# A change to a kernel

A Trainium2 kernel in raw Bass. Each change is traced through the code before it is run; then its result is given, and at the end why.

## The inputs

From the reference program:

~~~python
D_MODEL = 1024
BATCH = 1
SEQ = 256
DEPTH = 2
MEM_LEN = 256
HEAD_DIM = 64
LRU_WIDTH = 256
LRU_BLOCKS = 4
LRU_BLOCK = LRU_WIDTH // LRU_BLOCKS
CONV_WIDTH = 4
LRU_C = 8.0
FOX_HEADS = 8
FOX_WIDTH = FOX_HEADS * HEAD_DIM
RET_HEADS = 4
RET_WIDTH = RET_HEADS * HEAD_DIM
MIX_WIDTH = LRU_WIDTH + FOX_WIDTH + RET_WIDTH
SPLIT_SIZES = (LRU_WIDTH, LRU_WIDTH, FOX_WIDTH, FOX_WIDTH, FOX_WIDTH, FOX_HEADS, RET_WIDTH, RET_WIDTH, RET_WIDTH, RET_WIDTH)
IN_WIDTH = sum(SPLIT_SIZES)
CROSS_HEADS = 4
CROSS_HEAD_DIM = D_MODEL // CROSS_HEADS
D_FF = ((8 * D_MODEL + 3 * 256 - 1) // (3 * 256)) * 256
Q_BLOCK = 128
RET_CHUNK = 128
ROPE_THETA = 10000.0
EPS = 1e-6
DEPTH_2 = 1
D_MIX = D_MODEL
N_HEADS = 8
N_KV_HEADS = 2
D_ATTN = N_HEADS * HEAD_DIM
D_KV = N_KV_HEADS * HEAD_DIM
WINDOW = 128
BLOCK = 128
D_GMLP = D_MIX - D_ATTN
CHUNK = 128
N_GMLP_GROUPS = 8
GMLP_GROUP_DIM = D_GMLP // N_GMLP_GROUPS
D_IN = D_ATTN + 2 * D_KV + 2 * D_GMLP
N_EXPERTS = 16
CAPACITY_FACTOR = 2
def setup_inputs(seed=0):
    out = dict(first_inputs(seed))
    for name, value in second_inputs(seed + 1).items():
        if name != "x":
            out[name + "_2"] = value
    return out
def setup_inputs(seed=0):
    import zlib
    import numpy as np
    out = dict(_drawn_inputs(seed))
    spreads = {}
    factors = {'b_rg': 8.0,
     'b_ig': 8.0,
     'post_ffn_g': 3.208,
     'b_ada_2': 6.329,
     'norm_pre_mix_2': 3.564,
     'norm_post_mix_2': 4.075,
     'sink_2': 64.0,
     'sgu_ln_g_2': 21.609,
     'sgu_ln_b_2': 200.0,
     'b_s_2': 5.673,
     'norm_out_attn_2': 5.071,
     'norm_out_gmlp_2': 5.338,
     'norm_post_ffn_2': 4.462}
    for name, (base, spread) in spreads.items():
        noise = np.random.default_rng([zlib.crc32(name.encode()), seed]).standard_normal(out[name].shape)
        drawn = base * np.exp(spread * noise) if base else spread * noise
        out[name] = __import__('jax').numpy.asarray(drawn.astype(out[name].dtype))
    for name, factor in factors.items():
        out[name] = (out[name] * factor).astype(out[name].dtype)
    return out
~~~

## The kernel

This version passes the check below. Parts that the changes do not touch are left out, as marked.

~~~python
from contextlib import ExitStack
import math
import numpy as np
import concourse.bass as bass
from concourse import mybir
F32 = mybir.dt.float32
I32 = mybir.dt.int32
F32R = mybir.dt.float32r
ALU = mybir.AluOpType
ACT = mybir.ActivationFunctionType
AX = mybir.AxisListType
EPS = 1e-6
# ... lines 13 to 48 left out
BIG = 5632
# ... lines 50 to 56 left out
    def up(self, family, *key, by=1):
        n = self.count[family] = self.count.get(family, 0) + by
        assert ((family, *key) not in self.value) if self.first else self.value[(family, *key)] == (family, n), (family, key)
        self.value[(family, *key)] = (family, n)
        return self.sem(family), by
    def step(self, family):
        self.count[family] = self.count.get(family, 0) + 1
        return self.sem(family), 1
# ... lines 65 to 68 left out
    def at(self, *name):
        family, n = self.value.get(name, (name[0], 1)) if self.first else self.value[name]
        return self.sem(family), n
# ... lines 72 to 76 left out
class Banks:
# ... lines 78 to 82 left out
    def take(self, name, hold):
        i = self.next % 4
        while i in self.held.values():
            i = (i + 1) % 4
        self.next = i + 1
        self.n[i] += 1
        self.uses[name] = (i, self.n[i])
        if hold:
            self.held[name] = i
        return i, self.n[i]
# ... lines 93 to 111 left out
class Beside:
# ... lines 113 to 116 left out
    def step(self, n=1):
        for _ in range(n):
            for jobs in self.lanes:
                if jobs:
                    try:
                        next(jobs[0])
                    except StopIteration:
                        jobs.pop(0)
    def finish(self, job):
        while any(job in jobs for jobs in self.lanes):
            self.step()
# ... lines 128 to 159 left out
def memory(nc, ctx):
    M = Memory()
    def sb(name, shape, dt=F32, at=ctx):
        return at.enter_context(nc.sbuf_tensor(name, shape, dt))
    M.PS = ctx.enter_context(nc.psum_tensor("PS", [128, 8, 512], F32))
# ... lines 165 to 167 left out
    M.SEL = sb("SEL", [128, 2, 512])
    sb("above", [128, 1024])
    C1, N1 = CN1[:, 0:NCONST + 4096], CN1[:, NCONST + 4096:NCONST + 8192]
    M.CST, M.AD = C1[:, 0:NCONST], [C1[:, NCONST + 256 * i:NCONST + 256 + 256 * i] for i in range(2)]
    J1 = C1[:, NCONST + 512:NCONST + 512 + 3584]
    M.ID = M.CST[:, 0:128]
    M.XN, M.GA = (N1[:, 2048 * i:2048 * i + 2048].rearrange("p (a b) -> p a b", a=2) for i in range(2))
    M.PP = [J1[:, 512 * i:512 + 512 * i] for i in range(3)]
    M.PQ = [J1[:, 1536 + 512 * i:2048 + 512 * i] for i in range(2)]
    M.JK = J1[:, 2560:3584]
    M.DG, M.D2, M.D3 = (M.JK[:, 256 * i:256 * i + 256] for i in range(1, 4))
    M.TEMP = [M.JK[:, 256 * i:256 * i + 256] for i in range(4)]
    M.SQ = M.JK[:, 256:768]
    M.PT = sb("PT", [128, PC["n"]])
    M.X = sb("X", [128, 2, 1024])
    M.AHEAD = sb("AHEAD", [128, 512 * AHEAD])
    M.XS0 = sb("XS0", [128, 8, 32])[:, :, :]
    M.WRG, M.FOLD = (sb(name, [128, size])[:, :] for name, size in (("WRG", 144), ("FOLD", 16)))
    M.WR = sb("WR", [128, 8, 16])
    M.T = sb("T", [128, 288])
    with ExitStack() as early:
        M.CSN = sb("CSN", [128, 4, 32], F32, early)
        M.FH, M.FL = (sb(n, [128, 64], F32R, early)[:, 0:64].rearrange("p (a b) -> p a b", a=8) for n in ("FH", "FL"))
    M.R4 = sb("R4", [128, 2, 128])
    M.WF = sb("WF", [128, 8, 8])
    M.ONE = sb("ONE", [128, 8], F32R)
    with ExitStack() as first:
        M.S = sb("S", [128, 10240], F32, first)
        M.BD = sb("BD", [128, 4, 128], F32, first)
        M.MEM = [sb(n, [128, 8, 256], F32R, first) for n in ("MEMh", "MEMl")]
        M.HT2 = sb("HT", [128, 2, 8, 256], F32R, first)
        M.HT = [M.HT2[:, i] for i in range(2)]
        M.SLOT = [sb(f"W{i}", [128, 2048], F32, first)[:, :] for i in range(NW - 1)]
        M.WH, M.WL, mx = [None, None], [None, None], [None, None]
# ... lines 202 to 207 left out
        M.MX = [Chunks(mx[0][:, i], mx[1][:, i]) for i in range(2)]
    M.XS = sb("XS", [128, 8, 512])
    sb("hidden", [128, 512])
    M.WB = sb("WB", [128, BIG * 6])
    HALF, WB = M.WB[:, BIG // 2:BIG], M.WB[:, BIG:BIG * 6]
    M.LC, M.LP = M.WF[:, :, :].rearrange("p a b -> p (a b)")[:, 0:16], M.DG
    M.HF = N1[:, 0:2048].rearrange("p (a b) -> p a b", a=8)
    M.YA = N1[:, 0:2048].rearrange("p (a b) -> p a b", a=2)
    M.W1 = N1[:, 2048:3072].rearrange("p (a b) -> p a b", a=4)
    M.SEL0, M.WIDE = ([C1[:, C_ONES + 32 * t:C_ONES + 32 * t + n] for t in range(2)] for n in (32, 128))
    M.NID = M.CSN[0:16, 0, 0:16]
    M.PLACE = [(10240 + BIG * i, 10240 + BIG * i + BIG) for i in range(5)]
    M.PLACE.insert(1, None)
    M.BIG = [WB[:, BIG * i:BIG * i + BIG] for i in range(5)]
# ... lines 222 to 224 left out
    M.HALVES = [CN1[:, 320 + BIG:320 + BIG + BIG // 2], HALF]
# ... lines 226 to 232 left out
    M.GB = view(9216, 1024)
    M.XN1 = view(7168, 2, 1024)
    M.QT, M.KT, M.V = view(0, 4, 256), view(1024, 4, 256), view(2048, 2, 512)
    M.XC, M.LY = view(3072, 2, 256), view(3584, 2, 256)
    M.A1, M.A2, M.A3, M.A4 = (view(4096 + 512 * i, 2, 256) for i in range(4))
    M.LX = view(5120, 2, 259)
    M.RQ, M.RK, M.RV, M.RG = (view(6144 + 512 * i, 2, 256) for i in range(4))
    M.QR, M.KR, M.S1 = view(8192, 2, 256), view(8704, 2, 256), view(9216, 2, 256)
    M.R1, M.R2 = (v.rearrange("p (t h f) -> p t h f", t=2, h=4) for v in (M.DG, M.D2))
    M.ZF = [v[0:8, :] for v in (M.DG, M.D2, M.D3, M.JK[:, 0:256])]
    M.CN = M.MX[0][0:72, 6, :]
    M.ANG = M.S[:, 9728:9792].rearrange("p (t f) -> p t f", t=2)
    M.TURNS = M.S[:, 9792:9856].rearrange("p (t f) -> p t f", t=2)
    M.REST = M.S[:, 9856:9984].rearrange("p (s t f) -> p s t f", s=2, t=2)
    M.CQ, M.TMP = view(0, 8, 256), view(0, 2, 1024)
    M.TMP2 = view(8192, 2, 1024)
    M.CV, M.CK = M.XN, N1[:, 2048:4096].rearrange("p (a b) -> p a b", a=8)
    M.A = [view(512 * i, 2, 256) for i in range(2)]
    M.FG, M.FU = view(1024, 2, 256), view(1536, 2, 256)
    M.AK = view(2048, 8, 128)
    M.AS = [M.AK[:, :, 32 * i:32 * i + 32] for i in range(4)]
    M.AW = [view(3072 + 2048 * i, 8, 256) for i in range(2)]
    M.K2, M.V2 = view(1024, 2, 256), view(1536, 2, 128)
    M.VG, M.UG = view(1792, 2, 512), view(2816, 2, 512)
    M.G1, M.G2 = view(3840, 2, 512), view(4864, 2, 512)
    M.WS, M.LN = view(5888, 8, 128), view(6912, 2, 512)
    M.AT, M.GM = view(7936, 2, 512), view(8960, 2, 512)
    NEW = C1[:, 320:320 + BIG]
    M.HD = [view(4096, 704)] + [NEW[:, 704 * (i % 2):704 * (i % 2) + 704] for i in range(1, 16)]
    M.HH = [view(5504, 22, 32)] + [NEW[:, 1408 + 704 * (i % 2):2112 + 704 * (i % 2)].rearrange("p (u c) -> p u c", u=22)
                                   for i in range(1, 16)]
    M.SG = [view(6912, 256)] + [NEW[:, 2816 + 256 * (i % 2):3072 + 256 * (i % 2)] for i in range(1, 16)]
    M.XK = [view(5632, 8, 128), view(6656, 6, 128)]
    M.DN = [view(8192, 2, 512)] + [NEW[:, 3328 + 1024 * (i % 2):4352 + 1024 * (i % 2)].rearrange("p (a b) -> p a b", a=2)
                                   for i in range(1, 16)]
    M.small, at = {}, 0
# ... lines 269 to 273 left out
        M.small[name] = M.T[:, at:at + n]
# ... lines 275 to 278 left out
def tensor_program(e, C):
    up, at, same, M = C.sig.up, C.sig.at, C.sig.same, C.M
    PS, HT, MX, MEM, X, S = M.PS, M.HT, M.MX, M.MEM, M.X, M.S
    beside = Beside()
    C.units.begin()
    C.banks.begin()
    def par(name, i=0, n=1):
        a = PC[name][0] + i
        return M.PT[:, a:a + n]
    def take(name, hold=False):
        i, k = C.banks.take(name, hold)
        if k > 1:
            e.wait_ge(C.sig.sem(f"bank{i}"), k - 1)
        return PS[:, 4 + i, :]
# ... lines 293 to 301 left out
    def mm(o, l, r, start, stop):
        return e.matmul(o, l, r, start=start, stop=stop, skip_group_check=True)
# ... lines 304 to 307 left out
    def unit(name, l, kind, n, off=0, halves=False):
        m = C.units.add(name, l, kind, n, off)
        i = m % 2
        e.wait_ge(*(at("low", m, "half") if halves else at("low", m)))
# ... lines 312 to 315 left out
    def proj_normed(name, l, n, to, norm):
        m, u = unit(name, l, "cols", n)
        ps = two(take(to, hold=True))
        for k in range(8):
            e.wait_ge(*at("hi", norm, k))
# ... lines 321 to 333 left out
    def proj_first(name, l, n, to, norm):
        m = C.units.add(name, l, "cols", n, 0)
        u = [x[m % 2][:, :].rearrange("p (a b) -> p a b", a=8) for x in (M.WH, M.WL)]
        ps = two(take(to, hold=True))
        for k in range(8):
            if k % 4 == 0:
                e.wait_ge(*(at("high_rest") if k else at("high", m)))
            e.wait_ge(*at("hi", norm, k))
# ... lines 342 to 344 left out
        for k in range(8):
            if k % 4 == 0:
                e.wait_ge(*(at("low", m) if k else at("low", m, "half")))
# ... lines 348 to 357 left out
    def proj_t(name, l, n, src, to, off=0, norm=None, halves=False):
        m, u = unit(name, l, "cols", n, off, halves)
        ps = two(take(to, hold=True))
        for j in range(2):
            for k in range(8):
                if norm and j == 0:
                    e.wait_ge(*at("biased_low", k))
                if halves and j == 0 and k == 4:
                    e.wait_ge(*at("low", m))
                ins = mm3(ps[:, j, :], part(u, slice(None), k, slice(128 * j, 128 * j + 128)), part(src, slice(None), k),
                          k == 0, k == 7)
            if j:
                ins.then_inc(*up("unit", m))
            beside.step()
        drop(to)
        same(("full", *to), ("unit", m))
    def halves_normed(name, l, n, to, b, norm):
        m, u = unit(name, l, "cols", n)
        ps = [given((*to, j), b + j) for j in range(2)]
        for k in range(8):
            e.wait_ge(*at("hi", norm, k))
# ... lines 379 to 406 left out
        ps = two(take(to, hold=True))
# ... lines 408 to 451 left out
    def busy(name, n, by=M.CST[:, 0:256]):
        use = ("busy", *name)
        ps = take(use)
        for _ in range(n):
            ins = mm(ps[:, 0:256], M.ID, by, True, True)
        ins.then_inc(*C.freed(*use))
# ... lines 458 to 498 left out
        ps, acc, ones = given(("ada", n), 3 - BASE[i // 12]), products(i, M), M.CST[:, C_ONES:C_ONES + 128]
# ... lines 500 to 508 left out
    def mixer(l):
# ... lines 510 to 521 left out
        def recurrence():
# ... lines 523 to 526 left out
            for g in range(2):
                ps = two(take(("gate", l, g)))
# ... lines 529 to 531 left out
                yield
            for _ in range(6):
                yield
# ... lines 535 to 541 stand in the diff
            beside.add(parameters(), memory, lane=1)
        proj_t("w_in", l, 2, HT, ("q", l, 0))
        proj_t("w_in", l, 4, HT, ("kk", l, 0))
        proj_r("w_in", l, 6, HT, ("vv", l, 0))
        beside.finish(fg)
# ... lines 547 to 569 left out
        def turned(h):
            P = M.PP[(12 * l + h) % 3]
            ps = PS[:, 2, :]
            if h:
                e.wait_ge(*at("pt_out", l, h - 1))
            elif l:
                e.wait_ge(*at("yfree", "ffn", l - 1, 1, 0))
            e.wait_ge(*at("probs", l, h))
            for j in range(3):
                ins = e.transpose(ps[:, 128 * j:128 * j + 128], P[:, 128 * j:128 * j + 128], M.ID)
            ins.then_inc(*up("pt", l, h))
        def values(c):
            pair, ps = (2 * c, 2 * c + 1), PS[:, 3, 0:256]
            if c:
                e.wait_ge(*at("o_out", l, c - 1))
            elif l:
                e.wait_ge(*at("yfree", "ffn", l - 1, 1, 1))
            e.wait_ge(*at("pt_out", l, 2 * c + 1))
            if c % 2 == 0:
                e.wait_ge(*free("vv", l, c // 2))
            for m, (a, b, q) in enumerate(((0, 256, 0), (128, 256, 256))):
                for h in pair:
                    po = 64 * (h % 2)
                    ins = mm(ps[po:po + 64, a:b], M.V[:, m, 64 * h:64 * h + 64], M.PQ[h % 2][:, q:q + b - a], m == 0, m == 1)
            ins.then_inc(*up("pv", l, 2 * c + 1))
            same(("pv", l, 2 * c), ("pv", l, 2 * c + 1))
        def heads(i):
# ... lines 597 to 679 left out
    def cross(l):
# ... lines 681 to 695 left out
        def turned(h):
            P = M.PP[h % 3]
            ps = take(("cp", l, h))
            e.wait_ge(*at("cprobs", l, h))
            for m in range(2):
                for t in range(2):
                    ins = e.transpose(ps[:, 256 * m + 128 * t:256 * m + 128 * t + 128],
                                      P[:, 256 * t + 128 * m:256 * t + 128 * m + 128], M.ID)
            ins.then_inc(*up("full", "cp", l, h))
        def values(h):
            Q = M.PQ[h % 2]
            ps = two(take(("co", l, h)))
            e.wait_ge(*free("cp", l, h))
            if h == 0:
                for n in range(4):
                    e.wait_ge(*free("v", l, n))
            for d in range(2):
                for m in range(2):
                    ins = mm(ps[:, d, :], M.CV[:, m, 256 * h + 128 * d:256 * h + 128 * d + 128], Q[:, 256 * m:256 * m + 256],
                             m == 0, m == 1)
            ins.then_inc(*up("full", "co", l, h))
# ... lines 717 to 766 left out
        ins = mm(warm[:, 0:256], M.BD[:, 0, :], flat(M.BD[:, 0:2, :]), True, True)
    ins.then_inc(*C.freed("busy", "warm"))
# ... lines 769 to 778 left out
    def second():
# ... lines 780 to 809 left out
        def turned(h):
            P = M.PP[h % 3]
            e.wait_ge(*(at("pt_out", "second", h - 1) if h else at("yfree", "ffn", 1, 1, 0)))
            e.wait_ge(*at("exp", "second", h))
            for m in range(2):
                for t in range(2):
                    ins = e.transpose(PS[:, 2, 256 * m + 128 * t:256 * m + 128 * t + 128],
                                      P[:, 256 * t + 128 * m:256 * t + 128 * m + 128], M.ID)
            ins.then_inc(*up("pt", "second", h))
        def values(c):
            e.wait_ge(*(at("o2_out", 2 * c - 1) if c else at("yfree", "ffn", 1, 1, 1)))
            e.wait_ge(*at("pt_out", "second", 2 * c + 1))
            for h in (2 * c, 2 * c + 1):
                Q = M.PQ[h % 2]
                for t in range(2):
                    a = 128 * (h % 2) + 64 * t
                    for m in range(2):
                        ins = mm(PS[:, 3, a:a + 64], Q[:, 256 * m + 128 * t:256 * m + 128 * t + 128],
                                 M.V2[:, m, 64 * (h // 4):64 * (h // 4) + 64], m == 0, m == 1)
            ins.then_inc(*up("pv", "second", 2 * c + 1))
            same(("pv", "second", 2 * c), ("pv", "second", 2 * c + 1))
# ... lines 831 to 850 left out
        heads = attention()
        beside.add(heads)
        proj_t("w_in_2", 0, 1, HT, ("q2", 1))
        for j, (name, n) in enumerate((("v", 0), ("v", 1), ("u", 0))):
            proj_r("w_in_2", 0, (5, 6, 3)[j], HT, (name + "g", n))
        sgu = [take(("sgu", t), hold=True) for t in range(2)]
        proj_r("w_in_2", 0, 4, HT, ("ug", 1))
        for ps in sgu:
            mm(ps.rearrange("p (g c) -> p g c", g=8), M.ID, par("b_s", 0, 8).unsqueeze(2).broadcast_to([128, 8, 64]), True, False)
        e.wait_ge(*at("ws"))
        for t, ps in enumerate(sgu):
            e.wait_ge(*at("vn", t))
            for g in range(8):
                ins = mm(ps[:, 64 * g:64 * g + 64], M.WS[:, g, :], M.VG[:, t, 64 * g:64 * g + 64], False, g == 7)
# ... lines 865 to 880 stand in the diff
        beside.finish(rows)
        e.wait_ge(*free("turn", ("at",), 0))
# ... lines 883 to 887 left out
    def turn_x(t):
        e.wait_ge(*at("x", "mix2", t, 1))
        for a in range(2):
            ps = take(("x_t", t, a))
# ... lines 892 to 894 left out
    def logit_parts(t):
        ps = take(("lgp", t))
        e.wait_ge(*at("wrg"))
        for k in range(8):
            if k % 4 == 0:
                e.wait_ge(*free("x_t", t, k // 4))
            g = 32 * (k % 4)
# ... lines 902 to 913 stand in the diff
    ps = take(("lg",))
    for t in range(2):
# ... lines 916 to 918 left out
    aff = M.small["aff"]
    busy(("exp", 2), 3)
    ps = take(("aff_t",))
# ... lines 922 to 1012 left out
    def down(ex, i):
# ... lines 1014 to 1021 left out
        if i == 0:
            e.wait_ge(*at("turned", ex))
        halves = range(11 * i, 11 * i + 11)
# ... lines 1025 to 1041 left out
    for ex in range(16):
        for m in range(2):
# ... lines 1044 to 1047 left out
            for k in order:
# ... lines 1049 to 1052 left out
                if C.loads - 1 == EXTRA:
                    e.wait_ge(*at(f"half{k % 2}"))
# ... lines 1055 to 1100 left out
def scalar_program(e, C):
    up, at, M, K = C.sig.up, C.sig.at, C.M, C.M.small
    PS, HT, MX, MEM, X = M.PS, M.HT, M.MX, M.MEM, M.X
# ... lines 1104 to 1108 left out
    def par(name, i=0, n=1):
        a = PC[name][0] + i
        return M.PT[:, a:a + n]
# ... lines 1112 to 1132 left out
    def full(*use):
        e.wait_ge(*at("full", *use))
        i, _ = C.banks.uses[use]
        return PS[:, 4 + i, :]
# ... lines 1137 to 1147 left out
    def turning(name, dst, first, chunks, gain):
        for k0 in range(0, chunks, 2):
            ps = two(full("turn", name, k0))
            for k in (k0, k0 + 1):
                g = 1.0 if gain is None else gain[:, k:k + 1]
                e.activation(dst[0][:, first + k, :], ps[:, k - k0, :], ACT.Identity, scale=g).then_inc(*up("hi", name, k))
            yield
    def norming(name, gain, ready, src, dst, rows, pad):
        squares(name, src, ready)
        yield
        scaled(name, src, rows)
# ... lines 1159 to 1168 stand in the diff
    def layer_norming(name, gain, ready):
        squares(name, X, ready)
# ... lines 1171 to 1173 left out
        normed(name, gain)
# ... lines 1175 to 1210 left out
    def parameters():
        e.wait_ge(*at("par"))
        for l in range(2):
            e.activation(K["sp2"][:, 2 * l:2 * l + 2], par(f"lam{l}", 0, 2), ACT.Abs).then_inc(*step("act_step"))
# ... lines 1215 to 1221 left out
        e.activation(K["cs"], par("c", 0, 8), ACT.Tanh, scale=0.5).then_inc(*up("c_tanh"))
# ... lines 1223 to 1230 left out
    def mixer(l):
# ... lines 1232 to 1285 left out
        e.activation(M.LY, two(full("ly", l)), ACT.Copy).then_inc(*freed("ly", l))
# ... lines 1287 to 1297 left out
        def scores(h):
# ... lines 1299 to 1303 left out
            ins.then_inc(*up("exp", l, h))
        def turned(h):
            e.wait_ge(*at("pt", l, h))
            if h >= 2:
                e.wait_ge(*at("pv", l, h - 2))
            e.activation(M.PQ[h % 2][:, 0:384], PS[:, 2, 0:384], ACT.Copy).then_inc(*up("pt_out", l, h))
            if h == 7:
                C.sig.same(("yfree", "heads", l, 1, 0), ("pt_out", l, h))
        def values(h):
            if h % 2:
                e.wait_ge(*at("pv", l, h))
                e.activation(MX[0][:, 2 + h // 2, :], PS[:, 3, 0:256], ACT.Copy).then_inc(*up("o_high", l, h // 2))
        def heads(i):
# ... lines 1317 to 1367 left out
    def cross(l):
# ... lines 1369 to 1381 left out
        def turned(h):
            ps = full("cp", l, h)
            if h >= 2:
                e.wait_ge(*at("full", "co", l, h - 2))
            e.activation(M.PQ[h % 2], ps, ACT.Copy).then_inc(*freed("cp", l, h))
        def values(h):
            ps = two(full("co", l, h))
            if h == 0:
                e.wait_ge(*at("y", "mix", l))
            e.activation(MX[0][:, 2 * h:2 * h + 2, :], ps, ACT.Copy).then_inc(*up("co_high", l, h))
# ... lines 1392 to 1415 left out
    def ffn(l):
        def halves(o, what, l, n, b):
# ... lines 1418 to 1457 left out
    squares(("mix", 0), X, ("x",))
    scaled(("mix", 0))
    e.wait_ge(*at("w0", 0))
    e.activation(M.WH[0][:, 0:1024], M.SLOT[0][:, 0:1024], ACT.Copy).then_inc(*up("high", 0))
# ... lines 1462 to 1468 stand in the diff
        post_squares(("mix", l))
        norm_after(("post_mix", l), layer_norming(("cross", l), par(f"pre_cross{l}", 0, 8), ("x", "mix", l)), l)
        cross(l)
        post_squares(("cross", l))
        norm_after(("post_cross", l), layer_norming(("ffn", l), par(f"pre_ffn{l}", 0, 8), ("x", "cross", l)), 1)
        ffn(l)
        post_squares(("ffn", l))
        if l == 0:
            norm_after(("post_ffn", 0), layer_norming(("mix", 1), par("pre_mix1", 0, 8), ("x", "ffn", 0)), 1)
    def second():
# ... lines 1479 to 1481 left out
        for k0 in (0, 4):
            for k in (k0 + 2, k0 + 3):
# ... lines 1484 to 1486 left out
                e.activation(M.TEMP[k % 4], two(PS[:, k % 4, :])[:, k // 4, :], ACT.Identity, scale=K["gs"][:, k:k + 1],
                             bias=K["MT"][:, k:k + 1]).then_inc(*C.sig.step("act_step"))
            for k in range(k0, k0 + 4):
                e.wait_ge(*(now("act_step") if k % 4 > 1 else at("biased", k)))
                e.activation(HT[0][:, k, :], M.TEMP[k % 4], ACT.Copy).then_inc(*up("hi", ("mix2",), k))
# ... lines 1492 to 1501 left out
        def turned(h):
            e.wait_ge(*at("pt", "second", h))
            if h >= 2:
                e.wait_ge(*at("pv", "second", h - 2))
            e.activation(M.PQ[h % 2], PS[:, 2, :], ACT.Copy).then_inc(*up("pt_out", "second", h))
            if h == 7:
                C.sig.same(("yfree", "heads2", 1, 0), ("pt_out", "second", h))
        def step(i, between=None, *args):
            if 2 <= i < 10:
                turned(i - 2)
            if between:
                between(*args)
            if i < 8:
                scores(i)
# ... lines 1516 to 1545 left out
            step(i + 1)
        gelu_square("u", 0)
        unit()
# ... lines 1549 to 1554 stand in the diff
            e.wait_ge(*at("rstd", name, 0))
# ... lines 1556 to 1565 stand in the diff
        half_scaled(("at",), M.AT, K["rs"])
        unit()
        run_all(turning(("at",), MX, 0, 4, par("noa2", 0, 4)))
# ... lines 1569 to 1572 left out
    squares(("exp",), X, ("x", "mix2"), (0,))
# ... lines 1574 to 1576 left out
    squares(("exp",), X, ("x", "mix2"), (1,))
# ... lines 1578 to 1592 left out
    for ex in range(16):
        if ex >= 2:
            e.wait_ge(*at("turned", ex - 2))
# ... lines 1596 to 1611 left out
def vector_program(e, C):
    up, at, M, K = C.sig.up, C.sig.at, C.M, C.M.small
    PS, HT, MX, MEM, X = M.PS, M.HT, M.MX, M.MEM, M.X
# ... lines 1615 to 1619 left out
    def par(name, i=0, n=1):
        a = PC[name][0] + i
        return M.PT[:, a:a + n]
    def step():
        return C.sig.step("dve_step")
# ... lines 1625 to 1636 left out
    def low_half(m, p):
        i, c = m % 2, slice(1024 * p, 1024 * p + 1024)
        e.wait_ge(*at("high", m))
        e.tensor_tensor(M.WL[i][:, c], M.SLOT[m % NW][:, c], M.WH[i][:, c].bitcast(F32),
                        ALU.subtract).then_inc(*(up("low", m) if p else up("low", m, "half")))
        done.add(m)
# ... lines 1643 to 1667 left out
    def full(*use):
        e.wait_ge(*at("full", *use))
        i, _ = C.banks.uses[use]
        return PS[:, 4 + i, :]
# ... lines 1672 to 1675 left out
    def norm_head(name, src=X, dst=M.XN1, together=False, behind=None):
# ... lines 1677 to 1679 left out
        for t in range(2):
            if not together:
                mean_square((name,), at("sq", name, t, 1), t, "ms")
            e.wait_ge(*at("rstd", name, t))
# ... lines 1684 to 1692 stand in the diff
        for k0 in range(0, chunks, 2):
            ps = two(full("turn", name, k0))
            e.wait_ge(*at("hi", name, k0 + 1))
            for k in (k0, k0 + 1):
                g = 1.0 if gain is None else gain[:, k:k + 1]
# ... lines 1698 to 1700 left out
    def norming(name, gain, dst=HT, *rows, pad=0):
        norm_head(name, *rows)
        for _ in range(1 + pad):
            yield
        yield from turning(name, dst, 0, 8, gain)
# ... lines 1706 to 1712 stand in the diff
    def post_norm(y, gain, src=None, tmp=M.TMP, between=None, before_sum=None):
        for t in range(2):
            if t and between:
                between()
            for h in range(2):
# ... lines 1718 to 1723 left out
                g = gain[:, c]
# ... lines 1725 to 1784 left out
    def parameters():
        e.wait_ge(*at("par"))
# ... lines 1787 to 1809 left out
        stt(K["cs"], K["cs"], 1.0, par("c", 0, 8), ALU.add, ALU.mult).then_inc(*step())
# ... lines 1811 to 1854 left out
    def mixer(l):
        ZF = M.ZF
        def forget():
# ... lines 1858 to 1882 left out
            e.tensor_tensor_scan(ZF[0], ZF[2], K["zero"][0:8, :].broadcast_to([8, 256]), 0.0, ALU.add, ALU.add).then_inc(*step())
# ... lines 1884 to 1890 left out
        def recurrence():
            e.wait_ge(*free("lx", l))
            for c in range(2):
                o = M.XC[:, c, :]
                w = [par(f"conv_w{l}", 2 * j + c) for j in range(4)]
                ts(o, M.LX[:, c, 3:259], w[3], par(f"conv_b{l}", c), ALU.mult, ALU.add).then_inc(*step())
# ... lines 1897 to 1967 left out
        def probabilities(h):
            P, col = M.PP[(12 * l + h) % 3], 2 * h
            e.wait_ge(*at("exp", l, h))
# ... lines 1971 to 1975 left out
        def values(h):
            if h % 2:
                c = h // 2
                e.wait_ge(*at("o_high", l, c))
                e.tensor_tensor(MX[1][:, 2 + c, :], PS[:, 3, 0:256], MX[0][:, 2 + c, :].bitcast(F32), ALU.subtract).then_inc(
                    *up("o_out", l, c))
                if c == 3:
                    same(("yfree", "heads", l, 1, 1), ("o_out", l, c))
        def heads(i):
# ... lines 1985 to 2056 left out
    def cross(l):
# ... lines 2058 to 2070 left out
        def values(h):
            ps = two(full("co", l, h))
            e.wait_ge(*at("co_high", l, h))
            e.tensor_tensor(MX[1][:, 2 * h:2 * h + 2, :], ps, MX[0][:, 2 * h:2 * h + 2, :].bitcast(F32), ALU.subtract).then_inc(
                *freed("co", l, h))
# ... lines 2076 to 2103 left out
    def ffn(l):
# ... lines 2105 to 2109 left out
        for n in range(11):
# ... lines 2111 to 2113 left out
            def halves(o, what):
# ... lines 2115 to 2158 left out
    nrm = layer_norming(("mix", 0), par("pre_mix0", 0, 8))
# ... lines 2160 to 2162 left out
    low_half(0, 0)
    e.wait_ge(*at("high_rest"))
# ... lines 2165 to 2170 stand in the diff
    ins.then_inc(*up("one_hot"))
    for l in range(2):
        mixer(l)
        e.wait_ge(*at("gb", "mix", l))
        post_norm(("mix", l), M.GB, between=None if l else ahead)
        norm_after(("post_mix", l), ("cross", l), par(f"pre_cross{l}", 0, 8))
# ... lines 2177 to 2179 left out
        norm_after(("post_cross", l), ("ffn", l), par(f"pre_ffn{l}", 0, 8))
# ... lines 2181 to 2185 left out
    def second():
# ... lines 2187 to 2189 left out
        e.tensor_tensor(K["gs"][:, 8:16], par("npf2", 0, 8), K["MT"][:, 24:32], ALU.mult).then_inc(*up("gs"))
        norm_head(("mix2",), together=True, behind=lambda: low_half(here, 1))
        e.wait_ge(*at("gs"))
        for k0 in (0, 4):
            for k in (k0, k0 + 1):
# ... lines 2195 to 2197 left out
                ts(M.TEMP[k % 4], two(PS[:, k % 4, :])[:, k // 4, :], K["gs"][:, k:k + 1], K["MT"][:, k:k + 1], ALU.mult, ALU.add).then_inc(
                    *up("biased", k))
            for k in range(k0, k0 + 4):
                e.wait_ge(*at("hi", ("mix2",), k))
                e.tensor_tensor(HT[1][:, k, :], M.TEMP[k % 4], HT[0][:, k, :].bitcast(F32), ALU.subtract).then_inc(*up("biased_low", k))
# ... lines 2203 to 2214 left out
        def factors(h):
            col = 2 * h
            e.wait_ge(*at("exp", "second", h))
# ... lines 2218 to 2220 left out
        def values(c):
            h = 2 * c + 1
            e.wait_ge(*at("pv", "second", h))
            e.wait_ge(*at("rcp2", h))
            o = M.AT[:, :, 128 * c:128 * c + 128].rearrange("p t (h d) -> p h t d", h=2)
            e.tensor_tensor(o, PS[:, 3, 0:256].rearrange("p (h t d) -> p h t d", h=2, t=2),
                            K["rcp"][:, 4 * c:4 * c + 4].rearrange("p (h t) -> p h t", h=2).unsqueeze(3).broadcast_to([128, 2, 2, 64]),
                            ALU.mult).then_inc(*up("o2_out", h))
            if h == 7:
                same(("yfree", "heads2", 1, 1), ("o2_out", h))
# ... lines 2231 to 2295 left out
        ahead(1)
        here += 1
# ... lines 2298 to 2303 stand in the diff
            stt(M.GM[:, t, :], full("sgu", t), 0.5, M.UG[:, t, :], ALU.mult, ALU.mult).then_inc(*freed("sgu", t))
        def half_square(name, src, ss, ms):
# ... lines 2306 to 2313 left out
        gated(1)
        e.wait_ge(*free("sgu", 1))
        half_square(("gm",), M.GM, K["ss4"][:, 2:3], K["ms"])
# ... lines 2317 to 2324 stand in the diff
        values(3)
        unit()
# ... lines 2327 to 2332 left out
        run_all(turning(("at",), MX, 0, 4, par("noa2", 0, 4)))
        e.wait_ge(*at("wr"))
# ... lines 2335 to 2337 left out
        e.tensor_tensor(M.WRG[:, 0:128].rearrange("p (k e) -> p k e", k=8), M.WR[:, :, :],
                        K["gs"][:, 8:16].unsqueeze(2).broadcast_to([128, 8, 16]), ALU.mult).then_inc(*up("wrg"))
        unit()
        unit()
        e.tensor_tensor(two(M.GA[:, 1, :]), two(M.GA[:, 1, :]), M.XN[:, :, 512:1024], ALU.mult).then_inc(*up("ga_moe"))
        e.wait_ge(*at("ga_mix"))
# ... lines 2344 to 2350 stand in the diff
        if a == 0:
            mean_square((("exp",),), at("sq", ("exp",), 1, 1), 1, "ms")
    e.tensor_copy(M.LP[:, 128:256], full("lgp", 1)[:, 0:128]).then_inc(*freed("lgp", 1))
    lg, aff = full("lg"), K["aff"]
    for t in range(2):
        e.wait_ge(*at("rstd", ("exp",), t))
        c = slice(16 * t, 16 * t + 16)
        ins = stt(aff[:, c], lg[:, c], K["rs"][:, t:t + 1], M.LC, ALU.mult, ALU.add)
# ... lines 2359 to 2382 left out
    e.tensor_tensor_scan(pos, msk, K["zero"][0:16, :].broadcast_to([16, 256]), 0.0, ALU.add, ALU.add).then_inc(*up("pos"))
# ... lines 2384 to 2408 left out
    for ex in range(16):
# ... lines 2410 to 2419 left out
        e.transpose(M.HH[ex][:, :, :], M.HD[ex].rearrange("p (c u) -> p u c", u=22)).then_inc(*up("turned", ex))
# ... lines 2421 to 2442 left out
def gpsimd_program(e, C):
# ... lines 2444 to 2455 left out
    def gain(row, *to):
        e.dma_start(M.GB, row.broadcast_to([128, 1024])).then_inc(*up("gb", *to, by=16))
# ... lines 2458 to 2461 left out
    for l in range(2):
        rstd(("mix", l))
        e.wait_ge(*at("lo", ("mix", l), 7))
        e.dma_start(M.WF[:, :, :], D["w_in"][l][:, 2048:2056].rearrange("(k p) n -> p k n", p=128)).then_inc(*up("wf", l, by=16))
# ... lines 2466 to 2471 left out
        if l == 0:
            e.dma_start(M.WR[:, :, :], D["w_router_2"][0].rearrange("(p k) n -> p k n", k=8)).then_inc(*up("wr", by=16))
# ... lines 2474 to 2494 left out
        e.wait_ge(*at("x", "mix", l, 1, 1))
# ... lines 2496 to 2500 left out
        if l:
# ... lines 2502 to 2504 left out
            for g in range(2):
                e.dma_start(M.GA[:, g, :], D["b_ada_2"][0:1, 2048 + 3072 * g:3072 + 3072 * g].broadcast_to([128, 1024])).then_inc(
# ... lines 2507 to 2513 left out
    e.dma_start(M.LN[:, 0, :], D["sgu_ln_g_2"][0:1, :].broadcast_to([128, 512])).then_inc(*up("ln", 0, by=16))
    e.dma_start(M.LN[:, 1, :], D["sgu_ln_b_2"][0:1, :].broadcast_to([128, 512])).then_inc(*up("ln", by=16))
# ... lines 2516 to 2532 left out
def sync_program(e, C, out):
# ... lines 2534 to 2545 left out
    def load_modulation(i):
        e.wait_ge(*(at("ada_acc", ADA[i - 2]) if i % 12 > 1 else at("y", "mix", i // 12)))
# ... lines 2548 to 2556 left out
    e.dma_start(M.PT[:, :], D["params"]).then_inc(*up("par", by=16))
    e.dma_start(K["posf"].bitcast(I32), D["positions_t"]).then_inc(*up("sm", 0, by=16))
    e.dma_start(K["bf"][0:8, :], D["fox_b_t"]).then_inc(*up("sm", 1, by=16))
    e.dma_start(K["snk"], D["sink_2"].broadcast_to([128, 8])).then_inc(*up("sm", by=16))
# ... lines 2561 to 2574 left out
    def slots_split(lo, hi):
        for m in range(n - NW, n):
            slot = (18944, 20992, 23040, 27136)[(m - 1) % NW]
            if slot < hi and slot + 2048 > lo:
                e.wait_ge(*at("low", m))
    def opening():
        nonlocal c
        w = D["w_gate_2"][0, 0].rearrange("(p r) d -> p (r d)", p=128)
        early, half = M.PLACE[0][1] - 1024 - M.PLACE[0][0], BIG // 2
        w0 = D["w_down_2"][0, 0].rearrange("(p r) d -> p (r d)", p=128)
        e.dma_start(M.AHEAD[:, :], w0[:, 0:512 * AHEAD]).then_inc(*up("ahead", by=16))
        e.wait_ge(*at("full", "v", 1, 3))
        e.dma_start(M.BIG[0][:, 0:early], w[:, 0:early]).then_inc(*up("b0", "early", by=16))
# ... lines 2588 to 2600 stand in the diff
    def buffer():
        nonlocal c
# ... lines 2603 to 2609 left out
        else:
            lo, hi = M.PLACE[i]
# ... lines 2612 to 2623 left out
    for ex in range(16):
        for wname in ("w_gate_2", "w_up_2", "w_down_2")[0 if ex else 1:]:
            w = D[wname][0, ex].rearrange("(p r) d -> p (r d)", p=128)
            twin = False
            for i in range(4):
# ... lines 2629 to 2631 left out
                if c > EXTRA + 4 and i % 2 == 0 and place(c) != 0 and (ex, wname, i) != (15, "w_down_2", 2):
                    twin, p = True, BESIDE[place(c)]
                    _, sem, key = buffer()
                    _, other, behind = buffer()
                    e.dma_start(M.WB[:, BIG * p:BIG * (p + 2)], w[:, BIG * i:BIG * (i + 2)]).then_inc(*up(sem, key, by=16))
                    same((other, behind), (sem, key))
                    continue
                if c == EXTRA:
                    e.wait_ge(*at("full", "lg"))
                    e.wait_ge(*at("sq", ("exp",), 1, 1))
                    e.wait_ge(*at("ga_moe"))
                    for h in range(2):
                        lo = BIG * i + BIG // 2 * h
                        e.dma_start(M.HALVES[h], w[:, lo:lo + BIG // 2]).then_inc(*up(f"half{h}", by=16))
# ... lines 2646 to 2648 left out
                if (ex, wname, i) == (0, "w_down_2", 1):
                    lo = 512 * HEAD
                    e.wait_ge(*at("chunk", 0))
                    e.dma_start(M.BIG[0][:, BIG // 2:BIG // 2 + lo], w[:, BIG * i:BIG * i + lo]).then_inc(*up("head", by=16))
                    user[0] = c
                buf, sem, key = buffer()
                if (ex, wname, i) == (15, "w_down_2", 3):
                    for j, piece in enumerate(PIECES):
                        lo, hi = 512 * piece[0], 512 * piece[-1] + 512
                        e.dma_start(buf[:, lo:hi], w[:, BIG * i + lo:BIG * i + hi]).then_inc(*up(f"piece{j}", 0, by=16))
# ... lines 2659 to 2661 left out
                e.dma_start(buf[:, 0:BIG - lo], w[:, BIG * i + lo:BIG * i + BIG]).then_inc(*up(sem, key, by=16))
# ... lines 2663 to 2676 left out
    def freed(self, *use):
        i, _ = self.banks.uses[use]
        return self.sig.sem(f"bank{i}"), 1
# ... lines 2680 to 2743 left out
~~~

## The check

Each version is built for the chip and then run in the instruction-level simulator with its race detector on. The run must end, and the outputs must be finite and agree with the reference within bounds. A version can fail by a data race, a semaphore race, a deadlock, NaN or inf, wrong values, a read of memory that it has not written, or a refusal by the build. The simulator fills memory that was never written with NaN and refuses most reads of bytes that still belong to an earlier tile. The race detector takes semaphore waits and drains, with what follows from them, as order. Queue order serves between TensorE's matmuls and transposes, except in the row-tile case below; on another engine it does not order a compute instruction's write after an earlier compute instruction's read, whatever the distance. It also counts as data races, when nothing orders them, two engines on one PSUM bank and 32-partition quadrant, reads included; two matmuls from different row tiles of one tiling mode into one bank and quadrant; and two Pool instructions in which different Q7 cores both read or both write the same 16 partitions, the cores being counted from each operand's start partition. A wait on an engine's compute instruction covers its earlier compute instructions. Most reads of SBUF or PSUM bytes last written under another tensor's name are refused, padding included.

## Change 1, to the kernel above

~~~diff
--- before.py
+++ after.py
@@ -535,7 +535,7 @@
         (proj_normed if l else proj_first)("w_in", l, 0, ("lx", l), ("mix", l))
         fg, rec = forget(), recurrence()
         beside.add(fg)
-        proj_t("w_in", l, 1, HT, ("ly", l), halves=bool(l))
+        proj_t("w_in", l, 1, HT, ("ly", l), halves=True)
         beside.add(rec)
         memory = norming(("mem",), M.XN, 2)
         if l == 0:
@@ -865,16 +865,22 @@
             ins.then_inc(*up("full", "sgu", t))
             drop(("sgu", t))
         beside.step()
+        ps = take(("lc",))
+        e.wait_ge(*at("wr"))
+        e.wait_ge(*at("gs"))
+        for k in range(8):
+            ins = mm(ps[:, 0:16], M.small["MT"][:, 16 + k:17 + k].broadcast_to([128, 128]), M.WR[:, k, :], k == 0, k == 7)
+        ins.then_inc(*up("full", "lc"))
+        beside.finish(heads)
         e.wait_ge(*at("scaled_first", ("gm",), 1))
         e.wait_ge(*at("scaled_second", ("gm",), 0))
         for _ in turning(("gm",), [M.GM[:, 0, :], M.GM[:, 1, :]], 4):
             pass
-        beside.step()
+        busy(("gm", 1), 2)
         y = ("mix2",)
         e.wait_ge(*free("turn", ("gm",), 0))
         out_unit("w_out_2", 0, 2, y, of=("heads2",), start=True)
         e.wait_ge(*free("turn", ("gm",), 2))
-        beside.finish(heads)
         rows = attended()
         beside.add(rows)
         out_unit("w_out_2", 0, 3, y)
@@ -902,12 +908,7 @@
             ins = mm(ps[g:g + 32, 0:128], M.WRG[:, 16 * k:16 * k + 32], M.HF[:, k, 128 * t:128 * t + 128], k < 4, k >= 4)
         ins.then_inc(*up("full", "lgp", t))
     turn_x(0)
-    ps = take(("lc",))
-    e.wait_ge(*at("wr"))
-    e.wait_ge(*at("gs"))
-    for k in range(8):
-        ins = mm(ps[:, 0:16], M.small["MT"][:, 16 + k:17 + k].broadcast_to([128, 128]), M.WR[:, k, :], k == 0, k == 7)
-    ins.then_inc(*up("full", "lc"))
+    busy(("exp", 0), 2)
     turn_x(1)
     logit_parts(0)
     logit_parts(1)
@@ -1159,10 +1160,10 @@
         for _ in range(pad):
             yield
         yield from turning(name, dst, 0, 8, gain)
-    def normed(name, gain):
+    def normed(name, gain, apart=True):
         for k in range(8):
             e.wait_ge(*at("turned_in", *name, k % 4))
-            if k >= 4:
+            if k >= 4 and apart:
                 e.wait_ge(*at("lo", name, k - 4))
             e.activation(HT[0][:, k, :], two(PS[:, k % 4, :])[:, k // 4, :], ACT.Identity, scale=gain[:, k:k + 1]).then_inc(
                 *up("hi", name, k))
@@ -1462,7 +1463,7 @@
     done.add(0)
     here = 0
     e.wait_ge(*at("par"))
-    normed(("mix", 0), par("pre_mix0", 0, 8))
+    normed(("mix", 0), par("pre_mix0", 0, 8), apart=False)
     early()
     for l in range(2):
         mixer(l)
@@ -1549,6 +1550,7 @@
         turned(5)
         gelu_square("u", 1)
         gelu_tanh("u", 0)
+        turned(6)
         gelu_tanh("u", 1)
         scores(7)
         def half_scaled(name, src, rs):
@@ -1556,10 +1558,9 @@
             e.activation(src[:, 0, :], src[:, 0, :], ACT.Copy, scale=rs[:, 0:1]).then_inc(*up("scaled_second", name, 0))
         e.wait_ge(*free("sgu", 0))
         e.activation(M.XN[:, 0, 0:512], M.GM[:, 0, :], ACT.Square, accum_out=K["ss4"][:, 0:1]).then_inc(*up("gm_sq"))
+        turned(7)
         half_scaled(("gm",), M.GM, K["rs2"])
-        turned(6)
         run_all(turning(("gm",), MX, 4, 4, par("nog2", 0, 4)))
-        turned(7)
         unit()
         e.wait_ge(*at("o2_out", 7))
         e.activation(M.XN[:, 0, 0:512], M.AT[:, 0, :], ACT.Square, accum_out=K["ss4"][:, 1:2]).then_inc(*up("at_sq"))
@@ -1684,9 +1685,9 @@
             ts(dst[:, t, 0:512], src[:, t, 0:512], K["rs"][:, t:t + 1], None, ALU.mult).then_inc(*up("scaled_first", name, t))
         if behind:
             behind()
-    def normed(name, gain):
+    def normed(name, gain, behind=0):
         for k in range(8):
-            e.wait_ge(*at("hi", name, k))
+            e.wait_ge(*at("hi", name, k + behind if k < 4 else k))
             stt(HT[1][:, k, :], two(PS[:, k % 4, :])[:, k // 4, :], gain[:, k:k + 1], HT[0][:, k, :].bitcast(F32), ALU.mult, ALU.subtract).then_inc(
                 *up("lo", name, k))
     def turning(name, dst, first, chunks, gain):
@@ -1706,7 +1707,7 @@
     def layer_norming(name, gain, behind=None):
         norm_head(name, together=name != ("mix", 0), behind=behind)
         yield
-        normed(name, gain)
+        normed(name, gain, 4 if name == ("mix", 0) else 0)
     def run_all(job):
         for _ in job:
             pass
@@ -2165,6 +2166,8 @@
     low_half(0, 1)
     e.wait_ge(*at("par"))
     run_all(nrm)
+    low_half(1, 0)
+    low_half(1, 1)
     e.wait_ge(*at("id"))
     for i in range(2):
         ins = e.tensor_copy(M.ONE[64 * i:64 * i + 64, :], M.ID[0:64, 0:8])
@@ -2298,6 +2301,7 @@
         gelu_poly("u", 0)
         head_step(7)
         gelu_poly("u", 1)
+        values(2)
         gelu_out("u", 0)
         def gated(t):
             e.wait_ge(*at("gelu", "u", 1))
@@ -2317,8 +2321,8 @@
         e.wait_ge(*at("gm_sq"))
         ts(K["ms"][:, 0:1], K["ss4"][:, 0:1], 1.0 / 512, EPS, ALU.mult, ALU.add).then_inc(*up("ms", ("gm",), 0))
         factors(7)
+        e.tensor_copy(M.LC, full("lc")[:, 0:16]).then_inc(*freed("lc"))
         half_scaled(("gm",), M.GM, K["rs2"])
-        values(2)
         low_half(here, 0)
         low_half(here, 1)
         run_all(turning(("gm",), MX, 4, 4, par("nog2", 0, 4)))
@@ -2344,7 +2348,6 @@
         post_norm(("mix2",), M.GA[:, 0, :], tmp=M.TMP2)
     second()
     mean_square((("exp",),), at("sq", ("exp",), 0, 1), 0, "ms")
-    e.tensor_copy(M.LC, full("lc")[:, 0:16]).then_inc(*freed("lc"))
     for a in range(2):
         e.tensor_copy(M.HF[:, 4 * a:4 * a + 4, 128:256], full("x_t", 1, a).rearrange("p (k s) -> p k s", k=4)).then_inc(
             *freed("x_t", 1, a))
@@ -2588,13 +2591,13 @@
         e.wait_ge(*at("full", "ug", 1))
         e.dma_start(M.BIG[0][:, early:BIG], w[:, early:BIG]).then_inc(*up("b0", 0, by=16))
         e.dma_start(M.BIG[2][:, 0:half], w[:, BIG:BIG + half]).then_inc(*up("b2", "early", by=16))
-        slots_split(*M.PLACE[2])
-        e.dma_start(M.BIG[2][:, half:BIG], w[:, BIG + half:2 * BIG]).then_inc(*up("b2", 1, by=16))
         e.wait_ge(*C.free("sgu", 1))
         e.wait_ge(*at("pv", "second", 7))
         e.dma_start(M.BIG[6], w[:, 3 * BIG:4 * BIG]).then_inc(*up("b6", 3, by=16))
         e.wait_ge(*at("o2_out", 7))
         e.dma_start(M.BIG[1], w[:, 2 * BIG:3 * BIG]).then_inc(*up("b1", 2, by=16))
+        slots_split(*M.PLACE[2])
+        e.dma_start(M.BIG[2][:, half:BIG], w[:, BIG + half:2 * BIG]).then_inc(*up("b2", 1, by=16))
         for k in range(4):
             user[place(k)] = k
         c = 4
~~~

### Trace

1. The hunks, in order.
 - PE, `mixer`: the `("ly", l)` projection takes `halves=True` for l=0 too (unit 1, `low` semaphore).
 - PE, `second`: the `lc` matmuls move up behind the `sgu` groups (one rotating bank, `MT`, `WR`). `beside.finish(heads)` moves ahead of the `gm` turning. A step becomes `busy(("gm", 1), 2)`.
 - PE, after `turn_x(0)`: `lc` is replaced by `busy(("exp", 0), 2)`.
 - ACT `normed`: `apart=False` for `("mix", 0)` drops the `lo` wait.
 - ACT `second`: `turned(6)` goes before `gelu_tanh("u", 1)` and `turned(7)` behind `gm_sq` (bank 2, `PQ`).
 - DVE `normed`: for `("mix", 0)`, chunks 0 to 3 wait on `hi` of k+4.
 - DVE opening: `low_half(1, 0)` and `low_half(1, 1)` are added (`WL[1]`).
 - DVE `second`: `values(2)` moves before `gelu_out("u", 0)`, and the `M.LC` copy moves behind `factors(7)`.
 - SP: `slots_split` and the second half of `BIG[2]` move behind `BIG[1]`.

2. Unit 1 in halves. `unit` waits `at("low", m, "half")` with m=1, and `proj_t` waits `at("low", m)` at j=0, k=4. The added calls raise exactly these: `up("low", m) if p else up("low", m, "half")`. With p=0 columns 0:1024 are written, and with p=1 columns 1024:2048. Viewed as eight chunks of 256, these are k 0..3 and 4..7, so k=4 is the right place for the second wait.

3. Would unit 1 be split a second time by the later job? `low_half` does `done.add(m)`, the same bookkeeping that serves `low_half(0, ...)`. The body of the vector `unit` is left out; the set has no visible purpose other than that skip. Overwriting `WL[1]` needs no wait on an earlier unit, since unit 1 is the first user of index 1.

4. Could `e.wait_ge(*at("high", m))` with m=1 block the vector engine for ever? It stands after `run_all(nrm)`. The scalar engine reaches `early()` and `mixer(0)` once `normed` ends, and with `apart=False` it no longer waits on `lo`. The step that raises `high` 1 is left out. No printed scalar wait ahead of it needs a vector increment that now follows the added calls, so this stays a residual doubt.

5. Banks 0 to 3 in the first norm. Chunks k and k+4 share bank k%4. ACT reads banks 0,1,2,3,0,1,2,3 without waiting on DVE. Does DVE read a bank while ACT does? DVE k=0 waits `hi` 4, after which ACT has no read of bank 0 left; k=1 waits `hi` 5, k=3 waits `hi` 7, and k=4..7 wait on their own `hi`, already reached. The PSUM page of the Trainium skill counts two engines reading one bank and quadrant at once as a collision, and the new index keeps them apart. All other names keep `apart=True` and offset 0.

6. Bank rotation around `lc`. With the first bank of `q2` called a, and one bank per projection, the takes run: q2 a, vg0 a+1, vg1 a+2, ug0 a+3, sgu a and a+1, ug1 a+2, lc a+3. So `lc` waits for the release of ug0, the bank that the first `gm` turning used to take. The `gm` turnings now take a and a+1, needing `sgu` 0 and 1 freed, which their `scaled` waits imply. `busy` takes a+2 after ug1. Each take waits for k-1 releases, so the increments on a bank semaphore remain serial.

7. Is there a cycle among `lc`, `values(2)` and `gelu_out`? DVE `values(2)` needs `pv` 5, which needs ACT `turned(5)`, printed before `gelu_square("u", 1)`. If `pv` 5 came on PE only in `finish(heads)`, behind `lc`, and ug0 were freed only by `gelu_out`, a cycle would close. The old code had ACT `turned(6)` before its `gm` evacuation and PE stepping `heads` just before that turning, which points to pair 2 being issued by the step that still precedes `lc`. The releasing line of ug0 is left out, so no cycle can be shown.

8. `finish(heads)` before the `gm` turning. PE head 7 needs `exp` 7 (ACT `scores(7)`), `pt_out` 6 (ACT, earlier still) and `pt_out` 7. ACT `turned(7)` stands after `gm_sq`, which waits for DVE `gated(0)`, which waits for `full sgu 0`; PE issues that before `finish`. PE `values(3)` also waits `o2_out` 5 from the moved `values(2)`. `turned(7)` precedes `half_scaled`, so PE's later wait on `scaled_second` is met. Had `turned(7)` stayed behind the turning, PE would have stopped here; the two moves belong together.

9. PSUM and buffers of the heads. ACT `turned(6)` waits `pt` 6 and `pv` 4, the same count as `pv` 5, before rewriting `PQ[0]`; `turned(7)` waits `pv` 5 for `PQ[1]`. In bank 3, DVE reads after `pv` 5 and PE rewrites after `o2_out` 5. `rcp2` 5 belongs to factors ahead of the explicit `factors(7)`; its raising line is left out.

10. `M.LC` is `WF[:, 0:16]`, under its own name. The copy waits `full lc`, a PE increment behind all reads of `WF` in `mixer(1)`. The later `stt` reading it waits `rstd` of `exp`, which follows DVE `ms` increments issued after the copy. `lc` itself keeps its waits on `wr` and `gs`.

11. The busy matmuls read `M.CST[:, 0:256]`, also read by the kept `busy(("exp", 2), 3)`, so those constants still live. The use names differ from that one.

12. SP reorder. `BIG[2]` covers 15872 to 21504, and `slots_split` covers slots at 18944 and 20992; that wait still precedes the half that touches them. `BIG[6]` keeps `sgu` 1 and `pv` 7, and `BIG[1]` keeps `o2_out` 7. Their placement is left out, so whether either leaned on the `low` waits stays open. No printed wait needs these loads before the experts.

13. The riskiest access is the shared read of banks 0 to 3 in the first norm, closed by `k + behind if k < 4 else k`. The order of heads against gates closes by the paired moves. What remains lies in left-out lines: `high` 1, the release of ug0, and the place of `BIG[6]`. The forecast is a pass, with deadlock as the likeliest alternative.

Verdict before the run: it passes the check (chance of passing: 75 in 100).

### Result

The version passed the check. It also gave the right result on a Trainium2 chip.

## Why change 1 passed

A near version failed with a data race:

~~~text
PsumBankConflict: PSUM bank conflict (core 0): Activation READ(PS) and the earlier DVE READ(PS) both use PSUM bank 0, partitions 0-31, and nothing orders them: the earlier instruction is DVE instruction #8 and engine Activation is only synchronized with DVE instructions through #4.
[cut]
~~~

From that version to this one (the hunks that bear on the fault; 9 others are left out):

~~~diff
--- before.py
+++ after.py
@@ -1685,7 +1686,7 @@
         if behind:
             behind()
-    def normed(name, gain):
+    def normed(name, gain, behind=0):
         for k in range(8):
-            e.wait_ge(*at("hi", name, k))
+            e.wait_ge(*at("hi", name, k + behind if k < 4 else k))
             stt(HT[1][:, k, :], two(PS[:, k % 4, :])[:, k // 4, :], gain[:, k:k + 1], HT[0][:, k, :].bitcast(F32), ALU.mult, ALU.subtract).then_inc(
                 *up("lo", name, k))
@@ -1707,5 +1708,5 @@
         norm_head(name, together=name != ("mix", 0), behind=behind)
         yield
-        normed(name, gain)
+        normed(name, gain, 4 if name == ("mix", 0) else 0)
     def run_all(job):
         for _ in job:
~~~

The place most easily broken is the first norm. With `apart=False` the scalar engine no longer waits `at("lo", name, k - 4)` before `k >= 4`, so it reads PSUM banks 0,1,2,3,0,1,2,3 with no wait on the vector engine. Chunks k and k+4 share bank `k % 4`. The vector line `e.wait_ge(*at("hi", name, k + behind if k < 4 else k))`, with `behind` 4 from `normed(name, gain, 4 if name == ("mix", 0) else 0)`, holds the vector read of bank k until the scalar engine's second and last read of it is done; chunks 4 to 7 wait on their own `hi`.

The near version lacks exactly this: its vector `normed` waits `at("hi", name, k)`, so the vector read of bank 0 for k=0 may meet the scalar read for k=4. Its message says that: Activation READ and the earlier DVE READ on bank 0, partitions 0-31, with nothing ordering them. That the two reads are chunks 0 and 4 is likely; the message gives only the bank and DVE instruction #8.

The rule, that two engines' reads of one bank and quadrant count, is in the check and in the Trainium skill's PSUM page.

The paired moves of `finish(heads)` and `turned(7)` keep the head pipeline free of a cycle there: PE's `values(3)` waits for `pt_out` 7, so `turned(7)` may not stay behind the scalar engine's `gm` turning.

The trace in hindsight. The forecast was right. Step 5 decided it by the new index, and step 13 quotes the expression that the near version lacks. Step 8's account of `turned(7)` holds: the printed order puts it behind `gm_sq` and ahead of `half_scaled`.

Steps 3, 4, 7, 9 and 12 rest partly on left-out lines: the vector `unit` body, the raising of `high` 1, the release of the bank of ug0, the raising of `rcp2` and the placement of `BIG[6]`. Step 6's rotation assumes that the left-out parts take no other bank.

The pass settles the doubts about deadlock and about the load order in the simulator; the result on the chip was also right.

To carry over. When a wait between two engines reading the same PSUM banks is dropped, check that the other engine's wait now covers the last read of each bank by the first engine, not merely the read of the same chunk.
